# A change to a kernel

A Trainium2 kernel in raw Bass. Each change is traced through the code before it is run; then its result is given, and at the end why.

## The inputs

From the reference program:

~~~python
D_MODEL = 1024
BATCH = 1
SEQ = 1024
DEPTH = 2
CHUNK = 64
HEAD_DIM = 64
A_HEADS = 8
A_LEFT_CHUNKS = 8
A_BAND = (A_LEFT_CHUNKS + 1) * CHUNK
A_MAX_REL = 128
A_WIDTH = A_HEADS * HEAD_DIM
B_HEADS = 8
B_KV_HEADS = 2
B_WINDOW = 128
B_LEFT_CHUNKS = B_WINDOW // CHUNK - 1
B_BAND = (B_LEFT_CHUNKS + 1) * CHUNK
B_WIDTH = B_HEADS * HEAD_DIM
B_KV_WIDTH = B_KV_HEADS * HEAD_DIM
D_FF = ((8 * D_MODEL // 3 + 255) // 256) * 256
ROPE_THETA = 10000.0
EPS = 1e-6
NEG_INF = -1e30
IN_WIDTH = 3 * A_WIDTH + B_WIDTH + 2 * B_KV_WIDTH + 2 * D_MODEL
kernel_name = "hybrid_chunk_relbias_swa_sink_gated"
_drawn_inputs = setup_inputs
def setup_inputs(seed: int = 0) -> dict:
    key = jax.random.key(seed)
    ks = jax.random.split(key, 14)
    f32 = jnp.float32
    nrm = lambda k, shape, sc: jax.random.normal(k, shape, f32) * sc
    return {
        "x": nrm(ks[0], (BATCH, SEQ, D_MODEL), 1.0),
        "g_mix": 1.0 + nrm(ks[1], (DEPTH, D_MODEL), 0.02),
        "w_in": nrm(ks[2], (DEPTH, D_MODEL, IN_WIDTH), D_MODEL ** -0.5),
        "b_gate": nrm(ks[3], (DEPTH, 2 * D_MODEL), 0.01),
        "rel_table": nrm(ks[4], (DEPTH, 2 * A_MAX_REL + 1, A_HEADS), 0.5),
        "sinks": nrm(ks[5], (DEPTH, B_HEADS), 0.5),
        "w_branch_a": nrm(ks[6], (DEPTH, A_WIDTH, D_MODEL), A_WIDTH ** -0.5),
        "w_branch_b": nrm(ks[7], (DEPTH, B_WIDTH, D_MODEL), B_WIDTH ** -0.5),
        "w_out": nrm(ks[8], (DEPTH, D_MODEL, D_MODEL), D_MODEL ** -0.5),
        "g_ffn": 1.0 + nrm(ks[9], (DEPTH, D_MODEL), 0.02),
        "w_gate_up": nrm(ks[10], (DEPTH, D_MODEL, 2 * D_FF), D_MODEL ** -0.5),
        "w_down": nrm(ks[11], (DEPTH, D_FF, D_MODEL), D_FF ** -0.5),
        "g_final": 1.0 + nrm(ks[12], (D_MODEL,), 0.02),
    }
def setup_inputs(seed=0):
    import zlib
    import numpy as np
    out = dict(_drawn_inputs(seed))
    spreads = {}
    factors = {'g_mix': 8.0, 'b_gate': 8.0, 'sinks': 8.0, 'g_ffn': 2.674, 'g_final': 2.888}
    for name, (base, spread) in spreads.items():
        noise = np.random.default_rng([zlib.crc32(name.encode()), seed]).standard_normal(out[name].shape)
        drawn = base * np.exp(spread * noise) if base else spread * noise
        out[name] = __import__('jax').numpy.asarray(drawn.astype(out[name].dtype))
    for name, factor in factors.items():
        out[name] = (out[name] * factor).astype(out[name].dtype)
    return out
~~~

## The kernel

This version passes the check below. Parts that the changes do not touch are left out, as marked.

~~~python
from contextlib import ExitStack
import concourse.bass as bass
from concourse import mybir
F32 = mybir.dt.float32
F32R = mybir.dt.float32r
ALU = mybir.AluOpType
ACT = mybir.ActivationFunctionType
P = 128
SEQ = 1024
D = 1024
DEPTH = 2
KT = D // P
HALF = 512
NHALF = SEQ // HALF
CHUNK = 64
HD = 64
HEADS = 8
FIRST_PIECE = 2 * P
NPROBS = 3
NSTAT = 8
GROUPS = 4
NBLK = SEQ // P
A_BLOCKS = 5
A_COLS = A_BLOCKS * P
# ... lines 25 to 32 left out
PRODUCTS = 7
# ... lines 34 to 51 left out
IN_GATES = 3
GATE_TILES = 2 * (KT - IN_GATES)
LIN_TILES = 2 + 4 * GROUPS + 3 * KT + KT
TILES = GATE_TILES + 2 * KT
GATE_HALVES = NHALF * GATE_TILES
# ... lines 57 to 59 left out
UNITS_PER_GROUP = 4 * NBLK
UNITS = GROUPS * UNITS_PER_GROUP
PHASE = UNITS_PER_GROUP // 2
PHASES = 2 * GROUPS
IN_TILES = (("qa", 0), ("ka", 0), ("va", 0), ("vb", 0), ("kb", 0), ("qb", 0)) + tuple(
    kind for g in range(1, GROUPS) for kind in (("qa", g), ("ka", g), ("va", g), ("qb", g))) + tuple(
    ("gate", which) for n in range(IN_GATES) for which in range(2))
QKV_PAIRS = len(IN_TILES) // 2 - IN_GATES
IN_PAIRS = len(IN_TILES) // 2
IN_STEPS = PRODUCTS * IN_PAIRS
IN_FIRST = ((0, 2, 1, 3, 4, 5, 6), (0, 1, 3, 4, 2, 5, 6))
IN_ORDER = tuple(tuple((q, i) for i in first for q in range(2)) + tuple((q, i) for q in range(2, IN_PAIRS) for i in range(PRODUCTS))
                 for first in IN_FIRST)
# ... lines 73 to 90 stand in the diff
    if kind == "gate":
        return gate_tile(t - 2 * QKV_PAIRS)
    if g == 0:
        return ("qa", "ka", "kb", "vb", "qb", "va").index(kind)
    return 2 + 4 * g + ("qa", "ka", "qb", "va").index(kind)
def gate_tile(t):
    first = 2 * QKV_PAIRS
    n, which = divmod(t, 2)
    return first + which + (0 if n == 0 else 3 * n - 1 if n < KT - 1 else LIN_TILES - KT - 2 - first)
def lin_tile(t):
    first = 2 * QKV_PAIRS
    if t < GATE_TILES:
        return gate_tile(2 * IN_GATES + t)
    n = t - GATE_TILES
# ... lines 105 to 117 stand in the diff
FILL_A = ((3, 3, 3, 3, 2, 2, 2, 2, 2, 2, 2, 2, 1, 1, 1, 1), (2, 1, 1, 1, 1, 1, 1, 0, 1, 0, 1, 0, 1, 0, 1, 0))
FILL_B = (18, 18, 18, 14)
def fill_rate(s):
    phase, r = divmod(s, PHASE)
    g = phase // 2
    if phase % 2 == 0:
        return FILL_A[min(g, 1)][r]
# ... lines 125 to 130 stand in the diff
FILL_END.update({i: s for s in range(UNITS) for i, k in fill_steps(s) if k == KT - 1})
FILL_START = {0: -1}
FILL_START.update({i // NHALF: s for s in range(UNITS) for i, k in fill_steps(s) if k == 0 and i % NHALF == 0})
def unit(u):
    g, r = divmod(u, UNITS_PER_GROUP)
    return "AB"[r // PHASE], g, r % 2, r % PHASE // 2
def number_b(u):
    g, r = divmod(u, UNITS_PER_GROUP)
    return g * PHASE + r - PHASE + 1
def raw_slot(t):
    return 1 if t <= GATE_TILES + 1 else t % 2
def raw_uses(t):
    return sum(raw_slot(other) == raw_slot(t) for other in range(t + 1))
# ... lines 144 to 184 left out
def build(nc, x_t, w_lin, w_gu, w_dn_a, w_dn_b, gains, gate_bias, rel, sink_in, rope_in, consts_in, out_t):
    ctx = ExitStack()
    with ctx:
        def sem(name):
            return ctx.enter_context(nc.semaphore(name))
# ... lines 190 to 195 left out
        RING, TAB = R + 72 * KB, R + 96 * KB
        x_sb = at("x_sb", [P, KT, SEQ], F32, X)
        x_dram = nc.dram_tensor("x_saved", (P, KT, SEQ), F32, kind="Internal").ap()
        in_dram = nc.dram_tensor("in_saved", (2 * IN_PAIRS, NHALF, P, HALF), F32, kind="Internal").ap()
# ... lines 200 to 215 left out
        ka_hi = [at(f"ka_hi{e}", [P, SEQ], F32R, 32 * KB + 4 * KB * e) for e in range(2)]
        ka_lo = [at(f"ka_lo{e}", [P, SEQ], F32R, 40 * KB + 4 * KB * e) for e in range(2)]
        kb_hi = [at(f"kb_hi{e}", [P, SEQ], F32R, 160 * KB + 4 * KB * e) for e in range(2)]
        kb_lo = [at(f"kb_lo{e}", [P, SEQ], F32R, 53 * KB + 4 * KB * e) for e in range(2)]
        va = at("va", [P, NBLK, P], F32, 132 * KB)
        vb = at("vb", [P, NBLK, P], F32, 106 * KB)
        stage = [at(f"stage{i}", [P, HALF], F32, 140 * KB + 2 * KB * i) for i in range(2)]
# ... lines 223 to 267 left out
        rope = at("rope", [P, 2, SEQ], F32, TAB)
        ident = at("ident", [P, P], F32, TAB + 8 * KB)
# ... lines 270 to 279 left out
        ps = ctx.enter_context(nc.psum_tensor("ps", [P, 8, HALF], F32))
        flat = ps[:, :, :].rearrange("p b n -> p (b n)")
# ... lines 282 to 293 stand in the diff
            return x_sb[:, k, 0:HALF], x_sb[:, k, HALF:SEQ], x_sb[:, XK + k, 0:HALF], x_sb[:, XK + k, HALF:SEQ]
        def turned_sum(L, k):
# ... lines 296 to 376 left out
        stage_loaded = [sem("stage_loaded0"), sem("stage_loaded1")]
        swap_loaded = sem("swap_loaded")
        logit_kept = [sem("logit_kept0"), sem("logit_kept1")]
        gates_past = sem("gates_past")
# ... lines 381 to 387 stand in the diff
        rope_loaded = sem("rope_loaded")
        rope_step = sem("rope_step")
        rope_ready = sem("rope_ready")
        v_turned = sem("v_turned")
        v_ready = sem("v_ready")
# ... lines 393 to 395 left out
        scores_free = sem("scores_free")
        turned = sem("turned")
        turned_ready = sem("turned_ready")
# ... lines 399 to 404 left out
        pair_ready = sem("pair_ready")
# ... lines 406 to 487 left out
        def _(sp):
            sp.dma_start(gain[:, :, :], gains).then_inc(gain_loaded, 16)
            def load(L, t):
                slot = raw_slot(t)
                if t == 0:
                    sp.wait_ge(in_done, in_number(L, IN_PAIRS - 1, 1))
                elif t <= GATE_TILES + 1:
                    sp.wait_ge(tile_ready, L * TILES + t)
                elif t == GATE_TILES + 2:
                    for kept in logit_kept:
                        sp.wait_ge(kept, 16 * (L + 1) * (GATE_HALVES // 2))
                else:
                    sp.wait_ge(tile_ready, L * TILES + t - 1)
                src = w_lin[L * LIN_TILES + lin_tile(t)]
                sp.dma_start(w_raw[slot][:, :, :].rearrange("p k n -> p (k n)"), src).then_inc(tile_loaded[slot], 16)
# ... lines 503 to 507 left out
            def load_in_tile(L, q, t):
                src = w_lin[L * LIN_TILES + in_tile(2 * q + t)]
                dst = w_quarter[q][:, 2 * t:2 * t + 2, :, :].rearrange("p b k n -> p (b k n)")
                sp.dma_start(dst, src).then_inc(in_loaded[q] if t else in_early[q], 16)
            def first_x(j):
                for k in range(XK):
                    rows, cols = k + XK * (j // 2), slice(j % 2 * HALF, (j % 2 + 1) * HALF)
                    sp.dma_start(x_sb[:, rows, cols], x_t[:, rows, cols]).then_inc(x_loaded[j], 16)
# ... lines 516 to 527 left out
            def keep_in(L, q, j):
# ... lines 529 to 532 left out
                if q < QKV_PAIRS:
                    dst = in_dram[2 * q + j // 2, 1 - j % 2]
                else:
                    dst = gate_dram[q - QKV_PAIRS, 1 - j % 2, j // 2]
# ... lines 537 to 552 stand in the diff
                        sp.wait_ge(rope_sum, L * ROPES + rank(c))
                    for quad in range(4):
                        other = quad ^ 1
                        sp.dma_start(swapped[32 * quad:32 * quad + 32, :], in_dram[t, half, 32 * other:32 * other + 32, :]) \
                          .then_inc(swap_loaded, 16)
# ... lines 558 to 561 left out
            def load_gates(L, n, half):
                if n == 0:
                    sp.wait_ge(scores_done, (L + 1) * UNITS)
                elif n == 1:
                    sp.wait_ge(rope_ready, (L + 1) * ROPES)
# ... lines 567 to 574 left out
            def load_up(L, q):
                j = L * 2 * FF_TILES + 2 * tile_of_up(q)
                src = w_gu[bass.ds(j, 2)].rearrange("t p n -> p t n")
# ... lines 578 to 581 left out
                sp.dma_start(up_raw[q % 2][:, :, :, :].rearrange("p (t b) k n -> p t (b k n)", t=2), src).then_inc(up_loaded[q % 2], 16)
# ... lines 583 to 623 left out
            for L in range(DEPTH):
                if L == 0:
                    load_first(0)
                    for dst, src in ((ident[:, :], consts_in[:, 0:P]), (b_mask[:, :], consts_in[:, P:P + B_COLS]),
                                     (gbias[:, :], gate_bias), (sinks[:, :], sink_in)):
                        sp.dma_start(dst, src).then_inc(consts_loaded, 16)
# ... lines 630 to 640 left out
                load(L, 0)
                keep_in(L, IN_PAIRS - 1, 0)
                load_half(L, 0)
                load_half(L, 1)
                keep_in(L, IN_PAIRS - 1, 3)
                load_half(L, 2)
                keep_in(L, IN_PAIRS - 1, 2)
# ... lines 648 to 653 stand in the diff
                for s in range(UNITS + 3):
                    for c in range(CONV_AHEAD, len(CONV)):
                        if s == load_at(c):
                            load_half(L, c)
# ... lines 658 to 667 stand in the diff
                load(L, GATE_TILES + 1)
                for i in range(FILL_HALVES, GATE_HALVES):
                    keep_logit(L, i)
                load(L, GATE_TILES + 2)
                load(L, GATE_TILES + 3)
                for n in range(2, KT):
                    for half in range(NHALF):
                        load_gates(L, n, half)
                    load(L, GATE_TILES + 2 + n)
                for n in range(2, KT):
                    load(L, TILES - KT + n)
# ... lines 679 to 732 left out
        def _(pe):
# ... lines 734 to 740 left out
            def tokens(half):
                return slice(half * HALF, (half + 1) * HALF)
# ... lines 743 to 786 left out
            def last_spread(half):
# ... lines 788 to 791 left out
                mm.then_inc(rstd_done, 1)
            def project(L, q, i):
# ... lines 794 to 809 left out
                for k in range(XK):
                    if q == 0:
                        pe.wait_ge(in_op_made, op_number(L, i, k))
                    mm = product(out, up_hi[s % PRODUCTS][:, k, :], up_lo[s % PRODUCTS][:, k, :], in_hi[i][:, k, :], in_lo[i][:, k, :],
                                 k == 0 and i in (0, 1, 4), k == XK - 1)
                mm.then_inc(in_done, 1)
            def project_all(L):
                for s, (q, i) in enumerate(IN_ORDER[min(L, 1)]):
# ... lines 818 to 820 left out
                    if L > 0 and s == 9:
# ... lines 822 to 851 stand in the diff
                    mm = pe.matmul(out[:, c:d], q[:, queries], k_lo[:, k0 + c:k0 + d], start=False, stop=True)
                mm.then_inc(scores_done, 1)
            def turn(L, u):
                mixer, g, e, p = unit(u)
# ... lines 856 to 863 stand in the diff
                    mm = pe.transpose(t_ps[:, j * P:(j + 1) * P], probs[u % NPROBS][:, (first + j) * P:(first + j + 1) * P],
                                      ident[:, :])
                mm.then_inc(turned, 1)
            def weigh(L, u):
                mixer, g, e, p = unit(u)
                nb = key_blocks(mixer, p)
# ... lines 870 to 876 stand in the diff
                    pe.wait_ge(head_free, n - 1)
                for j in range(nb):
                    mm = pe.matmul(o_ps[n % 2][:, e * HD:(e + 1) * HD], probs_t[u % 2][:, j * P:(j + 1) * P], v[:, p + 1 - nb + j, e * HD:(e + 1) * HD],
                                   start=(j == 0), stop=(j == nb - 1))
                mm.then_inc(head_done, 1)
# ... lines 882 to 889 stand in the diff
                t, half = divmod(i, NHALF)
# ... lines 891 to 899 left out
                mm = three(bank(i % 2), t % 2, k, h, low, k == 0, k == KT - 1, half == 0 and k == 0)
                if k == KT - 1:
                    mm.then_inc(gate_done, 1)
            def last_gates(L):
                t = GATE_TILES - 1
                for part in range(2):
                    for half in range(NHALF):
# ... lines 907 to 910 left out
                        for j in range(XK):
                            k = j if part else XK + j
                            h, low = h_block(k, half)
                            mm = three(bank(half), t % 2, k, h, low, part == 0 and j == 0, part == 1 and j == XK - 1,
                                       part == 0 and half == 0 and j == 0)
                        if part == 1:
                            mm.then_inc(gate_done, 1)
                    if part == 0:
                        mm.then_inc(gates_past, 1)
            def attention(L):
# ... lines 921 to 923 left out
                for s in range(UNITS + 4):
                    if s < UNITS:
                        scores(L, s)
                    steps = fill_steps(s)
# ... lines 928 to 933 stand in the diff
                    if 3 <= s < UNITS + 3:
# ... lines 935 to 942 stand in the diff
                    pe.wait_ge(mix_ready, L * NHALF * KT + NHALF * n + half + 1)
                    for which in range(2):
                        for k in range(XK):
# ... lines 946 to 948 left out
                            mm = three(bank(4 + 2 * half + which), n % 2, j, o_hi[j][:, tokens(half)], o_lo[j][:, tokens(half)],
                                       k == 0, k == XK - 1, half == 0 and which == 0 and k == 0)
                    mm.then_inc(branch_done, 1)
            def project_out(L, n):
                s = n % 2
                pe.wait_ge(tile_ready, L * TILES + TILES - KT + n + 1)
                for half in range(NHALF):
                    pe.wait_ge(x_mid, L * NHALF * KT + NHALF * n + half + 1)
                    for k in range(KT):
                        if n == 0:
                            pe.wait_ge(m_ready, L * MIX_PARTS + NHALF * k + half + 1)
                        mm = three(bank(2 * s + half), s, k, m_hi[:, k, tokens(half)], m_lo[:, k, tokens(half)],
                                   k == 0, k == KT - 1, half == 0 and k == 0)
                    mm.then_inc(out_proj_done, 1)
# ... lines 963 to 1031 left out
        def _(act):
            def tokens(half):
                return slice(half * HALF, (half + 1) * HALF)
# ... lines 1035 to 1094 left out
            def square_in(L, j):
# ... lines 1096 to 1107 left out
                act.activation(sq_buffer(L, j)[:, :], src, ACT.Square).then_inc(sq_ready, 1)
            def save_x(L, quarter):
                rows, cols = slice(quarter // 2 * XK, quarter // 2 * XK + XK), tokens(quarter % 2)
                act.wait_ge(*quarter_made(L, quarter, XK - 1))
                act.dma_start(x_dram[:, rows, cols], x_sb[:, rows, cols]).then_inc(x22_saved if quarter == 3 else x_saved, 16)
            def rms(n):
                act.wait_ge(col_done, n + 2)
                act.activation(rms_col[:, :], bank(5 if n % 2 else 1)[:, 0:NBLK], ACT.Sqrt, bias=eps[:, :], scale=1.0 / D).then_inc(rms_ready, 1)
            def take_rstd(n):
                act.wait_ge(rstd_done, n + 1)
                first = 6 * HALF if n % 2 else 0
                act.activation(rstd[:, :], flat[:, first:first + SEQ], ACT.Copy).then_inc(rstd_ready, 1)
            def load_rel(L, g):
                for e in range(2):
                    for r in range(2):
                        rows, cols = slice(r * 64, r * 64 + 64), slice(r * 64, r * 64 + 9 * CHUNK)
                        act.dma_start(rel_sb[rows, e, cols], rel[L * HEADS + 2 * g + e, rows, cols]).then_inc(rel_loaded, 16)
# ... lines 1125 to 1131 stand in the diff
                        act.wait_ge(in_kept[2], in_kept_at(L, 1))
                        if L > 0:
# ... lines 1134 to 1159 stand in the diff
                act.wait_ge(rope_sum, L * ROPES + rank(c) + 1)
                if kind == "qb" and g > 0 and half == 0:
                    act.wait_ge(scores_done, L * UNITS + g * UNITS_PER_GROUP)
                for e in range(2):
                    rows, others = slice(e * HD, (e + 1) * HD), slice((1 - e) * HD, (2 - e) * HD)
                    if kind == "qb":
                        op = act.activation(qbs[e][rows, cols], stage[c % 2][rows, :], ACT.Copy)
                    else:
# ... lines 1168 to 1180 stand in the diff
                c0, c1 = score_columns(mixer, p)
                act.wait_ge(scores_free, L * UNITS + u + 2)
                st = stat[:, u % NSTAT, :]
                buf = probs[u % NPROBS]
                if mixer == "B":
                    sink = sinks[:, bass.ds(L * HEADS + g + GROUPS * e, 1)]
                    act.activation(st[:, 4:5], sink, ACT.Exp, bias=st[:, 0:1])
                act.activation(buf[:, c0:c1], buf[:, c0:c1], ACT.Exp, bias=st[:, 0:1], scale=-1.0, accum_out=st[:, 3:4]).then_inc(softened, 1)
            def take_turned(L, u):
                mixer, _, _, p = unit(u)
                cols = key_blocks(mixer, p) * P
                act.wait_ge(turned, L * UNITS + u + 1)
                if u >= 2:
                    act.wait_ge(head_done, L * UNITS + u - 1)
                act.activation(probs_t[u % 2][:, 0:cols], t_ps[:, 0:cols], ACT.Copy).then_inc(turned_ready, 1)
            def take_pair(L, u):
                mixer, g, _, p = unit(u)
# ... lines 1198 to 1202 left out
                tile = g + (GROUPS if mixer == "B" else 0)
                act.activation(x_sb[:, tile, p * P:(p + 1) * P], p_ps, ACT.Copy).then_inc(pair_ready, 1)
            def attention(L):
                if L == 0:
# ... lines 1207 to 1214 stand in the diff
                        take_turned(L, s - 2)
                    if s >= 4 and s % 2 == 1:
                        take_pair(L, s - 4)
                    if s < UNITS:
                        soften(L, s)
# ... lines 1220 to 1232 stand in the diff
                        double_keys(L, c)
            def split_o(L):
                act.wait_ge(pair_ready, (L + 1) * (UNITS // 2))
                for j in range(KT):
                    if j == XK:
                        act.wait_ge(gates_past, L + 1)
                    act.activation(o_hi[j][:, :], x_sb[:, j, :], ACT.Copy).then_inc(o_hi_ready, 1)
            def open_gates(L, n, half):
                act.wait_ge(gate_loaded[n % 2], 32 * (L * XK + n // 2 + 1))
                for which in range(2):
                    act.activation(gated[n % 2][:, which, half, :], gated[n % 2][:, which, half, :], ACT.Sigmoid,
                                   bias=gbias[:, L * 2 * KT + which * KT + n:L * 2 * KT + which * KT + n + 1]).then_inc(gate_ready, 1)
            def raise_mix(L, n, half):
                act.wait_ge(mix_ready, L * NHALF * KT + NHALF * n + half + 1 + 2)
                act.activation(m_hi[:, n, tokens(half)], gated[n % 2][:, 0, half, :], ACT.Copy).then_inc(m_hi_ready, 1)
# ... lines 1248 to 1256 left out
            def keep_last(L, half):
                act.wait_ge(x_mid, L * NHALF * KT + NHALF * (KT - 1) + half + 1 + 4)
                act.dma_start(x_dram[:, KT - 1, tokens(half)], x_sb[:, KT - 1, tokens(half)]).then_inc(x_kept_late[1 + half], 16)
# ... lines 1260 to 1545 left out
        def _(dve):
            def tokens(half):
                return slice(half * HALF, (half + 1) * HALF)
# ... lines 1549 to 1782 left out
            def rest_of_in(L):
                for q in range(2, IN_PAIRS):
                    for i in range(PRODUCTS):
# ... lines 1786 to 1793 left out
                        if q == IN_PAIRS - 1 and i == 4:
                            prepare(L)
# ... lines 1796 to 1801 stand in the diff
                    dve.tensor_copy(sumsq[:, :], squares[:, :]).then_inc(sum_ready, 1)
# ... lines 1803 to 1808 left out
            def prepare(L):
# ... lines 1810 to 1816 left out
                last.then_inc(masks_made, 1)
# ... lines 1818 to 1837 stand in the diff
                kind, g, half = CONV[c]
# ... lines 1839 to 1845 stand in the diff
            def add_half(L, c):
                n = rank(c)
                dve.wait_ge(rope_step, 2 * (L * ROPES + n + 1))
                dve.tensor_tensor(stage[c % 2][:, :], stage[c % 2][:, :], swapped[:, :], ALU.add).then_inc(rope_sum, 1)
            def row_max(L, u):
                mixer, g, e, p = unit(u)
                c0, c1 = score_columns(mixer, p)
                if mixer == "A":
                    if u % UNITS_PER_GROUP == 0:
                        dve.wait_ge(rel_loaded, (L * GROUPS + g + 1) * 64)
                    bias = rel_sb[:, e, A_COLS - c1:A_COLS]
                else:
                    bias = b_mask[:, c0:c1]
                st = stat[:, u % NSTAT, :]
                buf = probs[u % NPROBS]
                if u >= NPROBS:
                    dve.wait_ge(turned, L * UNITS + u - NPROBS + 1)
                if c0 % P and u % PHASE < 2 + NPROBS:
# ... lines 1864 to 1870 stand in the diff
                st = stat[:, u % NSTAT - 1:u % NSTAT + 1, :]
                dve.wait_ge(softened, L * UNITS + u + 1)
                total = st[:, :, 3:4]
                if mixer == "B":
                    total = st[:, :, 5:6]
                    dve.tensor_tensor(total, st[:, :, 3:4], st[:, :, 4:5], ALU.add).then_inc(total_ready, 1)
                    dve.wait_ge(total_ready, L * (UNITS // 4) + (number_b(u) + 1) // 2)
                dve.reciprocal(st[:, :, 6:7], total).then_inc(inverse_ready, 1)
            def take_heads(L, u):
                n = L * (UNITS // 2) + u // 2
                dve.wait_ge(head_done, L * UNITS + u + 1)
                dve.wait_ge(inverse_ready, n + 1)
                if u >= 4:
                    dve.wait_ge(pair_turned, n - 1)
                inverse = stat[:, u % NSTAT - 1:u % NSTAT + 1, 6:7].to_broadcast([P, 2, HD])
                dve.tensor_tensor(o_tok[:, n % 2, :].rearrange("p (e d) -> p e d", e=2),
                                  o_ps[n % 2].rearrange("p (e d) -> p e d", e=2), inverse, ALU.mult).then_inc(head_free, 1)
            def scale_logit(L, i, b):
                t, half = divmod(i, NHALF)
                dve.wait_ge(gate_done, L * GATE_HALVES + i + 1)
                before = L * (GATE_HALVES // 2) + i // 2
                if before > 0:
# ... lines 1893 to 1911 stand in the diff
                        turn_half(L, c)
                    for c in conv_at(s - 1, "kb", "qb"):
                        add_half(L, c)
# ... lines 1915 to 1920 stand in the diff
                    dve.tensor_tensor(o_lo[j][:, :], x_sb[:, j, :], o_hi[j][:, :], ALU.subtract).then_inc(o_ready, 1)
# ... lines 1922 to 1930 left out
            def lower_mix(L, n, half):
                dve.wait_ge(m_hi_ready, L * MIX_PARTS + NHALF * n + half + 1)
                dve.tensor_tensor(m_lo[:, n, tokens(half)], gated[n % 2][:, 0, half, :], m_hi[:, n, tokens(half)],
                                  ALU.subtract).then_inc(m_ready, 1)
            def residual(n, half, src, signal):
                dve.tensor_tensor(x_sb[:, n, tokens(half)], src, x_sb[:, n, tokens(half)], ALU.add).then_inc(signal, 1)
            def lower_op(L, i, p, src, value):
                dve.wait_ge(op_raised, L * BUILT + value)
                dve.tensor_tensor(op_lo[i][:, p, :], src, op_hi[i][:, p, :], ALU.subtract).then_inc(op_made, 1)
            def mix_pair(L, p, j, x11, x12, x21, x22):
# ... lines 1941 to 1947 left out
                dve.tensor_tensor(out, a, b, ALU.subtract).then_inc(op_mixed, 1)
# ... lines 1949 to 2280 left out
def kernel(x, g_mix, w_in, b_gate, rel_table, sinks, w_branch_a, w_branch_b, w_out, g_ffn, w_gate_up, w_down, g_final):
# ... lines 2282 to 2291 left out
    A, B = HEADS * HD, HEADS * HD
# ... lines 2293 to 2322 left out
    index = np.clip(np.arange(P)[:, None] + far - np.arange(A_COLS)[None, :], -128, 128) + 128
    rel = np.moveaxis(rel_table[:, index, :], 3, 1).reshape(DEPTH * HEADS, P, A_COLS)
    half = HD // 2
# ... lines 2326 to 2328 left out
    rope = np.stack([np.tile(cos, (4, 1)), np.concatenate([-sin, sin, -sin, sin])], axis=1).astype(np.float32)
# ... lines 2330 to 2347 left out
~~~

## The check

Each version is built for the chip and then run in the instruction-level simulator with its race detector on. The run must end, and the outputs must be finite and agree with the reference within bounds. A version can fail by a data race, a semaphore race, a deadlock, NaN or inf, wrong values, a read of memory that it has not written, or a refusal by the build. The simulator fills memory that was never written with NaN and refuses most reads of bytes that still belong to an earlier tile.

## Change 1, to the kernel above

~~~diff
--- before.py
+++ after.py
@@ -73,18 +73,20 @@
 IN_OPS = 4 * (PRODUCTS + 1)
 IN_MIXED = 16
 IN_SUMS = 4 * XK
-CONV_AHEAD = 4
-CONV = (("qa", 0, 0), ("ka", 0, 0), ("qa", 0, 1), ("ka", 0, 1), ("va", 0, 0), ("kb", 0, 0), ("va", 0, 1), ("qb", 0, 0),
-        ("kb", 0, 1), ("vb", 0, 0), ("qb", 0, 1), ("vb", 0, 1)) + tuple(
-    item for g in range(1, GROUPS) for item in tuple((kind, g, half) for half in range(NHALF) for kind in ("qa", "ka", "va"))
+CONV_AHEAD = 6
+KEYS = ("ka0", "ka1")
+CONV = (("qa", 0, 0), ("ka0", 0, 0), ("ka1", 0, 0), ("qa", 0, 1), ("ka0", 0, 1), ("ka1", 0, 1), ("va", 0, 0), ("kb", 0, 0),
+        ("va", 0, 1), ("qb", 0, 0), ("kb", 0, 1), ("vb", 0, 0), ("qb", 0, 1), ("vb", 0, 1)) + tuple(
+    item for g in range(1, GROUPS) for item in tuple((kind, g, half) for half in range(NHALF) for kind in ("qa",) + KEYS + ("va",))
     + (("qb", g, 0), ("qb", g, 1)))
-CONV_START = (-9, -9, -9, -1, 1, 3, 5, 8, 12, 14, 18, 18, 24, 25, 28, 29, 31, 33, 36, 39) + tuple(
-    g * UNITS_PER_GROUP - PHASE + r for g in range(2, GROUPS) for r in (2, 4, 6, 8, 10, 12, PHASE + 2, PHASE + 6))
-CONV_SPAN = {"plain": 2, "value": 0, "rope": 3}
-CONV_CLASS = {"qa": "plain", "ka": "plain", "va": "value", "vb": "value", "kb": "rope", "qb": "rope"}
+CONV_START = (-9,) * CONV_AHEAD + (1, 3, 5, 8, 12, 14, 18, 18, 24, 25, 28, 29, 32, 33, 36, 38, 40, 43) + tuple(
+    g * UNITS_PER_GROUP - PHASE + r for g in range(2, GROUPS) for r in (2, 3, 6, 7, 10, 11, 14, 16, 18, 22))
+CONV_SPAN = {"query": 2, "key": 1, "value": 1, "rope": 3}
+CONV_CLASS = {"qa": "query", "ka0": "key", "ka1": "key", "va": "value", "vb": "value", "kb": "rope", "qb": "rope"}
 ROPES = NHALF * (1 + GROUPS)
-VALUES = NHALF * (1 + GROUPS)
-PLAINS = NHALF * 2 * GROUPS
+V_PARTS = 2
+VALUES = V_PARTS * NHALF * (1 + GROUPS)
+PLAINS = NHALF * 3 * GROUPS
 MIX_PARTS = NHALF * KT
 def in_tile(t):
     kind, g = IN_TILES[t]
@@ -105,13 +107,19 @@
     if n < KT:
         return first + 4 + 3 * n if n < KT - 2 else LIN_TILES - KT - 4 + n - KT + 2
     return LIN_TILES - KT + OUT_ORDER[n - KT]
+def of_kind(c):
+    kind = CONV_CLASS[CONV[c][0]]
+    return "plain" if kind in ("query", "key") else kind
 def rank(c):
-    return sum(CONV_CLASS[kind] == CONV_CLASS[CONV[c][0]] for kind, _, _ in CONV[:c])
+    return sum(of_kind(other) == of_kind(c) for other in range(c))
+def stage_loads(c):
+    return sum(2 if CONV[other][0] in KEYS else 1 for other in range(c % 2, c + 1, 2))
+STAGE_LOADS = tuple(stage_loads(len(CONV) - 2 + slot) for slot in range(2))
 def load_at(c):
     if c < CONV_AHEAD:
         return 0
-    ropes = [b for b in range(c) if CONV_CLASS[CONV[b][0]] == "rope"]
-    after = CONV_START[ropes[-1]] + 2 if ropes and CONV_CLASS[CONV[c][0]] == "rope" else 0
+    ropes = [b for b in range(c) if of_kind(b) == "rope"]
+    after = CONV_START[ropes[-1]] + 2 if ropes and of_kind(c) == "rope" else 0
     return max(CONV_START[c - 2] + CONV_SPAN[CONV_CLASS[CONV[c - 2][0]]] + 1, load_at(c - 1), after)
 def conv_at(s, *kinds):
     return [c for c, start in enumerate(CONV_START) if start == s and CONV[c][0] in kinds]
@@ -125,6 +133,8 @@
     return FILL_B[g] * (r + 1) // PHASE - FILL_B[g] * r // PHASE
 def fill_before(s):
     return FILL_FIRST + sum(fill_rate(j) for j in range(s))
+def values_before(s):
+    return sum(CONV_START[c] + part < s for c in range(len(CONV)) if of_kind(c) == "value" for part in range(V_PARTS))
 def fill_steps(s):
     return [divmod(j, KT) for j in range(fill_before(s), fill_before(s + 1))] if 0 <= s < UNITS else []
 FILL_END = {i: -1 for i in range(FILL_FIRST // KT)}
@@ -282,12 +292,13 @@
         def bank(b):
             return ps[:, b, :]
         t_ps = flat[:, 4 * HALF:4 * HALF + A_COLS]
-        p_ps = bank(5)[:, 2 * P:3 * P]
+        p_ps = bank(7)[:, 2 * P:3 * P]
         o_ps = [bank(6)[:, P * i:P * (i + 1)] for i in range(2)]
-        def s_ps(cols):
-            start = 2 * HALF + (FIRST_PIECE if cols > HALF else 0)
+        def s_ps(u, cols):
+            mixer, _, _, _ = unit(u)
+            start = (2 + u % 2) * HALF if mixer == "B" else 2 * HALF + (FIRST_PIECE if cols > HALF else 0)
             return flat[:, start:start + cols]
-        v_ps = bank(7)
+        v_ps = bank(7)[:, 0:2 * P]
         def gain_at(n, k):
             return gain[:, n, k:k + 1]
         def corners(k):
@@ -381,7 +392,6 @@
         gate_loaded = [sem("gate_loaded0"), sem("gate_loaded1")]
         plain_hi_ready = sem("plain_hi_ready")
         plain_ready = sem("plain_ready")
-        ka_doubled = sem("ka_doubled")
         kb_doubled = sem("kb_doubled")
         rope_sum = sem("rope_sum")
         rope_hi_ready = sem("rope_hi_ready")
@@ -537,16 +547,23 @@
                 sp.dma_start(dst, in_finished(q, j)).then_inc(in_kept[j], 16)
             def load_half(L, c):
                 kind, g, half = CONV[c]
-                t = IN_TILES.index((kind, g))
+                t = IN_TILES.index((kind[:2], g))
                 if c < 2:
                     sp.wait_ge(in_done, in_number(L, IN_PAIRS - 1, 3))
-                else:
-                    before = CONV_CLASS[CONV[c - 2][0]]
-                    done, each = {"plain": (plain_ready, PLAINS), "value": (v_turned, VALUES), "rope": (rope_ready, ROPES)}[before]
-                    sp.wait_ge(done, L * each + rank(c - 2) + 1)
+                elif of_kind(c - 2) == "plain":
+                    sp.wait_ge(plain_ready, L * PLAINS + rank(c - 2) + 1)
+                elif of_kind(c - 2) == "value":
+                    sp.wait_ge(v_turned, L * VALUES + V_PARTS * (rank(c - 2) + 1))
+                else:
+                    sp.wait_ge(rope_ready, L * ROPES + rank(c - 2) + 1)
                 sp.wait_ge(in_kept[2 * (t % 2) + 1 - half], in_kept_at(L, t // 2))
-                sp.dma_start(stage[c % 2][:, :], in_dram[t, half]).then_inc(stage_loaded[c % 2], 16)
-                if CONV_CLASS[kind] == "rope":
+                if kind in KEYS:
+                    e = KEYS.index(kind)
+                    for rows in (slice(0, HD), slice(HD, P)):
+                        sp.dma_start(stage[c % 2][rows, :], in_dram[t, half, e * HD:(e + 1) * HD, :]).then_inc(stage_loaded[c % 2], 16)
+                else:
+                    sp.dma_start(stage[c % 2][:, :], in_dram[t, half]).then_inc(stage_loaded[c % 2], 16)
+                if of_kind(c) == "rope":
                     if rank(c) == 0:
                         sp.wait_ge(in_done, (L + 1) * IN_STEPS)
                     else:
@@ -648,6 +665,8 @@
                 load_half(L, 3)
                 keep_in(L, IN_PAIRS - 1, 1)
                 load(L, 1)
+                load_half(L, 4)
+                load_half(L, 5)
                 for j in (0, 2, 3):
                     sp.wait_ge(in_kept[j], in_kept_at(L, IN_PAIRS - 1))
                 sp.dma_start(rope[:, :, :], rope_in).then_inc(rope_loaded, 16)
@@ -658,10 +677,9 @@
                     for i in range(FILL_HALVES):
                         if FILL_END[i] + 2 == s:
                             keep_logit(L, i)
-                    for t in range(2, GATE_TILES):
+                    for t in range(2, GATE_TILES + 1):
                         if FILL_START[t - 2] + 2 == s:
                             load(L, t)
-                load(L, GATE_TILES)
                 for n in range(2):
                     for half in range(NHALF):
                         load_gates(L, n, half)
@@ -822,30 +840,30 @@
                         sum_columns(2 * L)
                     if s == 10:
                         spread_rstd(2 * L)
-            def turn_values(L, c):
-                n = rank(c)
-                pe.wait_ge(stage_loaded[c % 2], 16 * (L * (len(CONV) // 2) + c // 2 + 1))
+            def turn_values(L, c, part):
+                n = L * VALUES + V_PARTS * rank(c) + part
+                pe.wait_ge(stage_loaded[c % 2], 16 * (L * STAGE_LOADS[c % 2] + stage_loads(c)))
                 if n > 0:
-                    pe.wait_ge(v_ready, L * VALUES + n)
-                for j in range(4):
-                    mm = pe.transpose(v_ps[:, j * P:(j + 1) * P], stage[c % 2][:, j * P:(j + 1) * P], ident[:, :])
+                    pe.wait_ge(v_ready, n)
+                for j in range(2):
+                    mm = pe.transpose(v_ps[:, j * P:(j + 1) * P], stage[c % 2][:, (2 * part + j) * P:(2 * part + j + 1) * P], ident[:, :])
                 mm.then_inc(v_turned, 1)
             def scores(L, u):
                 mixer, g, e, p = unit(u)
                 if mixer == "A":
                     if u % PHASE in (0, PHASE // 2):
-                        pe.wait_ge(ka_doubled, L * NHALF * GROUPS + NHALF * g + p // 4 + 1)
+                        pe.wait_ge(plain_ready, L * PLAINS + rank(CONV.index(("ka1", g, p // 4))) + 1)
                     q, k_hi, k_lo = qs[e], ka_hi[e], ka_lo[e]
                 else:
                     if u % PHASE in (0, PHASE // 2):
                         pe.wait_ge(kb_doubled, NHALF * L + p // 4 + 1)
                         pe.wait_ge(rope_ready, L * ROPES + rank(CONV.index(("qb", g, p // 4))) + 1)
                     q, k_hi, k_lo = qbs[e], kb_hi[e], kb_lo[e]
-                pe.wait_ge(scores_free, L * UNITS + u + 1)
+                pe.wait_ge(scores_free, L * UNITS + u + (0 if mixer == "B" and u % PHASE > 0 else 1))
                 c0, c1 = score_columns(mixer, p)
                 cols = c1 - c0
                 k0 = (p + 1) * P - cols
-                out = s_ps(cols)
+                out = s_ps(u, cols)
                 queries = slice(p * P, (p + 1) * P)
                 for c, d in ((0, cols),) if cols <= HALF else ((0, FIRST_PIECE), (FIRST_PIECE, cols)):
                     pe.matmul(out[:, c:d], q[:, queries], k_hi[:, k0 + c:k0 + d], start=True, stop=False)
@@ -856,8 +874,6 @@
                 pe.wait_ge(softened, L * UNITS + u + 1)
                 if u > 0:
                     pe.wait_ge(turned_ready, L * UNITS + u)
-                if u >= 4 and u % 2 == 0:
-                    pe.wait_ge(pair_ready, L * (UNITS // 2) + u // 2 - 1)
                 nb = key_blocks(mixer, p)
                 first = 0 if mixer == "A" else 2 - nb
                 for j in range(nb):
@@ -870,7 +886,7 @@
                 v = va if mixer == "A" else vb
                 if u % PHASE in (0, PHASE // 2):
                     c = CONV.index(("va", g, p // 4) if mixer == "A" else ("vb", 0, p // 4))
-                    pe.wait_ge(v_ready, L * VALUES + rank(c) + 1)
+                    pe.wait_ge(v_ready, L * VALUES + V_PARTS * (rank(c) + 1))
                 pe.wait_ge(turned_ready, L * UNITS + u + 1)
                 n = L * (UNITS // 2) + u // 2
                 if e == 0 and n > 1:
@@ -882,8 +898,7 @@
             def turn_pair(L, u):
                 n = L * (UNITS // 2) + u // 2
                 pe.wait_ge(head_free, n + 1)
-                pe.wait_ge(turned_ready, L * UNITS + min(u + 2, UNITS))
-                if u > 1:
+                if n > 0:
                     pe.wait_ge(pair_ready, n)
                 pe.transpose(p_ps, o_tok[:, n % 2, :], ident[:, :]).then_inc(pair_turned, 1)
             def gate_step(L, i, k):
@@ -928,6 +943,8 @@
                     for i, k in steps[:1]:
                         gate_step(L, i, k)
                     if s >= 4 and s % 2 == 1 and s - 4 < UNITS:
+                        if values_before(s) > 0:
+                            pe.wait_ge(v_ready, L * VALUES + values_before(s))
                         turn_pair(L, s - 4)
                     if 2 <= s < UNITS + 2:
                         turn(L, s - 2)
@@ -935,8 +952,11 @@
                         weigh(L, s - 3)
                     for i, k in steps[1:]:
                         gate_step(L, i, k)
-                    for c in conv_at(s, "va", "vb"):
-                        turn_values(L, c)
+                    for part in range(V_PARTS):
+                        for c in conv_at(s - part, "va", "vb"):
+                            if s > 4:
+                                pe.wait_ge(pair_ready, L * (UNITS // 2) + (s - 3) // 2)
+                            turn_values(L, c, part)
             def branches(L, n):
                 pe.wait_ge(tile_ready, L * TILES + GATE_TILES + n + 1)
                 for half in range(NHALF):
@@ -1125,7 +1145,7 @@
             def raise_half(L, c):
                 kind, g, half = CONV[c]
                 cols = slice(half * HALF, (half + 1) * HALF)
-                act.wait_ge(stage_loaded[c % 2], 16 * (L * (len(CONV) // 2) + c // 2 + 1))
+                act.wait_ge(stage_loaded[c % 2], 16 * (L * STAGE_LOADS[c % 2] + stage_loads(c)))
                 if kind == "qa":
                     if g == 0 and half == 0:
                         act.wait_ge(in_split, (L + 1) * IN_STEPS)
@@ -1134,26 +1154,21 @@
                             act.wait_ge(x_saved, 48 * L)
                     elif half == 0:
                         act.wait_ge(scores_done, L * UNITS + (g - 1) * UNITS_PER_GROUP + PHASE)
-                for e in range(2):
-                    rows, others = slice(e * HD, (e + 1) * HD), slice((1 - e) * HD, (2 - e) * HD)
-                    if kind == "qa":
+                if kind == "qa":
+                    for e in range(2):
+                        rows = slice(e * HD, (e + 1) * HD)
                         op = act.activation(qs[e][rows, cols], stage[c % 2][rows, :], ACT.Copy)
-                    else:
-                        act.activation(ka_hi[e][rows, cols], stage[c % 2][rows, :], ACT.Copy)
-                        op = act.activation(ka_hi[e][others, cols], stage[c % 2][rows, :], ACT.Copy)
+                else:
+                    op = act.activation(ka_hi[KEYS.index(kind)][:, cols], stage[c % 2][:, :], ACT.Copy)
                 op.then_inc(plain_hi_ready, 1)
             def double_keys(L, c):
                 kind, g, half = CONV[c]
                 cols = slice(half * HALF, (half + 1) * HALF)
-                if kind == "ka":
-                    act.wait_ge(plain_ready, L * PLAINS + rank(c) + 1)
-                else:
-                    act.wait_ge(rope_ready, L * ROPES + rank(c) + 1)
+                act.wait_ge(rope_ready, L * ROPES + rank(c) + 1)
                 for e in range(2):
                     rows, others = slice(e * HD, (e + 1) * HD), slice((1 - e) * HD, (2 - e) * HD)
-                    k = (ka_lo if kind == "ka" else kb_lo)[e]
-                    op = act.activation(k[others, cols], k[rows, cols], ACT.Copy)
-                op.then_inc(ka_doubled if kind == "ka" else kb_doubled, 1)
+                    op = act.activation(kb_lo[e][others, cols], kb_lo[e][rows, cols], ACT.Copy)
+                op.then_inc(kb_doubled, 1)
             def raise_turned(L, c):
                 kind, g, half = CONV[c]
                 cols = slice(half * HALF, (half + 1) * HALF)
@@ -1168,13 +1183,14 @@
                         act.activation(kb_hi[e][rows, cols], stage[c % 2][rows, :], ACT.Copy)
                         op = act.activation(kb_hi[e][others, cols], stage[c % 2][rows, :], ACT.Copy)
                 op.then_inc(rope_hi_ready, 1)
-            def take_values(L, c):
+            def take_values(L, c, part):
                 kind, g, half = CONV[c]
-                act.wait_ge(v_turned, L * VALUES + rank(c) + 1)
-                if kind == "va" and g > 0 and half == 0:
+                act.wait_ge(v_turned, L * VALUES + V_PARTS * rank(c) + part + 1)
+                if kind == "va" and g > 0 and half == 0 and part == 0:
                     act.wait_ge(head_done, L * UNITS + (g - 1) * UNITS_PER_GROUP + PHASE)
                 v = vb if kind == "vb" else va
-                act.activation(v[:, 4 * half:4 * half + 4, :], v_ps.rearrange("p (b d) -> p b d", d=P),
+                first = 4 * half + 2 * part
+                act.activation(v[:, first:first + 2, :], v_ps.rearrange("p (b d) -> p b d", d=P),
                                ACT.Copy).then_inc(v_ready, 1)
             def soften(L, u):
                 mixer, g, e, p = unit(u)
@@ -1207,8 +1223,6 @@
                     act.wait_ge(consts_loaded, 4 * 16)
                 for c in range(1, CONV_AHEAD):
                     raise_half(L, c)
-                    if c == 1:
-                        double_keys(L, c)
                 for s in range(UNITS + 4):
                     g, r = divmod(s, UNITS_PER_GROUP)
                     if 2 <= s < UNITS + 2:
@@ -1220,13 +1234,11 @@
                     if r == PHASE + 1 and g < GROUPS - 1:
                         act.wait_ge(scores_free, L * UNITS + s)
                         load_rel(L, g + 1)
-                    for c in conv_at(s, "qa", "ka"):
-                        if c >= CONV_AHEAD:
-                            raise_half(L, c)
-                    for c in conv_at(s - 3, "ka"):
-                        double_keys(L, c)
-                    for c in conv_at(s - 1, "va", "vb"):
-                        take_values(L, c)
+                    for c in conv_at(s, "qa", *KEYS):
+                        raise_half(L, c)
+                    for part in range(V_PARTS):
+                        for c in conv_at(s - 1 - part, "va", "vb"):
+                            take_values(L, c, part)
                     for c in conv_at(s - 2, "kb", "qb"):
                         raise_turned(L, c)
                     for c in conv_at(s - 4, "kb"):
@@ -1796,6 +1808,7 @@
                             lower_half(L, 0)
                         if q == IN_PAIRS - 1 and i == 5:
                             lower_half(L, 1)
+                            lower_half(L, 2)
             def add_squares(n, pos):
                 dve.wait_ge(sq_ready, sq_base(n) + pos + 1)
                 if pos == 0:
@@ -1818,20 +1831,23 @@
                 dve.wait_ge(masks_made, L + 1)
             def lower_half(L, c, parts=(0, 1)):
                 kind, g, half = CONV[c]
-                turned = CONV_CLASS[kind] == "rope"
+                turned = of_kind(c) == "rope"
                 if turned:
                     dve.wait_ge(rope_hi_ready, L * ROPES + rank(c) + 1)
                 else:
                     dve.wait_ge(plain_hi_ready, L * PLAINS + rank(c) + 1)
                 src = stage[c % 2]
+                if kind in KEYS:
+                    k = KEYS.index(kind)
+                    dve.tensor_tensor(ka_lo[k][:, tokens(half)], src[:, :], ka_hi[k][:, tokens(half)], ALU.subtract).then_inc(plain_ready, 1)
+                    return
                 for e in parts:
                     rows, others = slice(e * HD, (e + 1) * HD), slice((1 - e) * HD, (2 - e) * HD)
                     if kind in ("qa", "qb"):
                         q = (qbs if turned else qs)[e]
                         op = dve.tensor_tensor(q[others, tokens(half)], src[rows, :], q[rows, tokens(half)], ALU.subtract)
                     else:
-                        hi, lo = ((kb_hi, kb_lo) if turned else (ka_hi, ka_lo))
-                        op = dve.tensor_tensor(lo[e][rows, tokens(half)], src[rows, :], hi[e][rows, tokens(half)], ALU.subtract)
+                        op = dve.tensor_tensor(kb_lo[e][rows, tokens(half)], src[rows, :], kb_hi[e][rows, tokens(half)], ALU.subtract)
                 if e == 1:
                     op.then_inc(rope_ready if turned else plain_ready, 1)
             def turn_half(L, c):
@@ -1839,7 +1855,7 @@
                 n = rank(c)
                 if n == 0:
                     dve.wait_ge(rope_loaded, 16 * (L + 1))
-                dve.wait_ge(stage_loaded[c % 2], 16 * (L * (len(CONV) // 2) + c // 2 + 1))
+                dve.wait_ge(stage_loaded[c % 2], 16 * (L * STAGE_LOADS[c % 2] + stage_loads(c)))
                 dve.tensor_tensor(stage[c % 2][:, :], stage[c % 2][:, :], rope[:, 0, tokens(half)], ALU.mult).then_inc(rope_step, 1)
                 dve.wait_ge(swap_loaded, 64 * (L * ROPES + n + 1))
                 dve.tensor_tensor(swapped[:, :], swapped[:, :], rope[:, 1, tokens(half)], ALU.mult).then_inc(rope_step, 1)
@@ -1864,7 +1880,7 @@
                     dve.memset(buf[:, 0:c0], 0.0)
                 wait_apart(dve, scores_done, L * UNITS + u + 1)
                 least = 3e38 if mixer == "A" else less_sinks[:, bass.ds(L * HEADS + g + GROUPS * e, 1)]
-                dve.tensor_tensor_reduce(buf[:, c0:c1], s_ps(c1 - c0), bias, -1.0, least,
+                dve.tensor_tensor_reduce(buf[:, c0:c1], s_ps(u, c1 - c0), bias, -1.0, least,
                                          ALU.add, ALU.min, st[:, 0:1]).then_inc(scores_free, 1)
             def invert_pair(L, u):
                 mixer, g, e, p = unit(u)
@@ -1893,19 +1909,16 @@
                     dve.wait_ge(logit_kept[i % 2], 16 * before)
                 dve.tensor_tensor(logit[i % 2][:, :], bank(b), rstd[:, tokens(half)], ALU.mult).then_inc(logit_ready, 1)
             def attention(L):
-                for c in range(2, CONV_AHEAD):
+                for c in range(3, CONV_AHEAD):
                     lower_half(L, c)
                 for s in range(UNITS + 5):
                     if s < UNITS:
                         row_max(L, s)
-                    if s % 2 == 0 and 1 <= s <= UNITS:
-                        invert_pair(L, s - 1)
-                    if s % 2 == 0 and 3 <= s < UNITS + 3:
-                        take_heads(L, s - 3)
+                    for c in conv_at(s - 1, *KEYS):
+                        lower_half(L, c)
                     for e in range(2):
-                        for c in conv_at(s - 1 - e, "qa", "ka"):
-                            if c >= CONV_AHEAD:
-                                lower_half(L, c, (e,))
+                        for c in conv_at(s - 1 - e, "qa"):
+                            lower_half(L, c, (e,))
                     for c in conv_at(s - 3, "kb", "qb"):
                         lower_half(L, c)
                     for c in conv_at(s, "kb", "qb"):
@@ -1915,6 +1928,10 @@
                     for i in range(FILL_HALVES):
                         if FILL_END[i] == s - 1:
                             scale_logit(L, i, i % 2)
+                    if s % 2 == 0 and 1 <= s <= UNITS:
+                        invert_pair(L, s - 1)
+                    if s % 2 == 0 and 3 <= s < UNITS + 3:
+                        take_heads(L, s - 3)
             def split_o(L):
                 for j in range(KT):
                     dve.wait_ge(o_hi_ready, L * KT + j + 1)
~~~

### Trace

1. Hunks in order, no judgement.
- Constants: CONV_AHEAD 6, each `ka` item split into `ka0` and `ka1`, new CONV_START and CONV_SPAN, V_PARTS 2, VALUES 20, PLAINS 24.
- `stage_loads`, `STAGE_LOADS`: count DMAs per stage slot. `values_before(s)`: counts value parts issued before step s.
- PSUM: `p_ps` moves from bank 5 to bank 7, `s_ps` for mixer B alternates banks 2 and 3, `v_ps` shrinks to 256 columns of bank 7.
- SP: `load_half` uses two half-row DMAs for keys; two more early loads; gate loads move into the loop.
- PE: `turn_values` in parts, `scores` waits on `plain_ready` and B's relaxed `scores_free`, `turn` and `turn_pair` lose waits, `attention` gains a `v_ready` wait and a `pair_ready` wait.
- ACT: `raise_half` with full-height key copies, `double_keys` for kb only, `take_values` in parts.
- DVE: `lower_half` in one instruction for keys, reordered attention loop.

2. Table lengths. CONV has 14 + 3*(2*4+2) = 44 items. CONV_START has 6 + 18 + 2*10 = 44. Items: 6 = va half 0 at step 1, 7 = kb at 3, 8 = va half 1 at 5, 9 = qb at 8, 11 = vb at 14, 13 = vb at 18. For g=1, 14 = qa at 24, 15 = ka0 at 25, 16 = ka1 at 28. Plains are 3 per half and group: 3*2*4 = 24, matching PLAINS. Value items number 2 + 8 = 10, times 2 parts = 20, matching VALUES. These counts close.

3. Stage counts. Slot 1 holds c = 1 (ka0, two DMAs), 3 (qa, one), 5 (ka1, two). `stage_loads(3)` = 3, and c=3 waits for 48. The DMA of c=5 is issued only after `plain_ready` covers c=3, so its increments cannot fill that wait. The two key DMAs cover rows 0-63 and 64-127 of stage, each from the same 64 head rows, so both halves hold head e. `ka_hi[e]` and `ka_lo[e]` are then written on all 128 rows, the same content that doubling gave. Closed.

4. Does B's alternating bank let PE overwrite unread scores? `soften` for u waits `scores_free` u+2, so the count starts one ahead. A wait for u means row_max(u-2) has finished. At u=17, unit 15 (A, banks 2-3) is done, unit 16 uses bank 2, unit 17 uses bank 3. At u=18, unit 16 is done. At u=16 and at u=32 the wait is u+1, so all earlier readers are done. PE writes one bank while DVE reads the other, and the Trainium skill's PSUM page forbids overlap only within one bank and quadrant. Closed.

5. `p_ps` has left bank 5, so `turn_pair` no longer needs `turned_ready`, and `turn` no longer needs `pair_ready`: `t_ps` covers bank 4 and columns 0-127 of bank 5, which ACT reads alone and which `turn` guards with `turned_ready` u. Bank 7 now holds both `p_ps` (columns 256-383) and `v_ps` (0-255), so PE writes to one must not meet ACT reads of the other. The new waits are meant to order that. The write side in `turn_values`: at s=6 it waits `pair_ready` (6-3)//2 = 1, the pair transposed at s=5. That read is ordered.

6. The other side: `if values_before(s) > 0: pe.wait_ge(v_ready, L * VALUES + values_before(s))` before `turn_pair(L, s - 4)`. Does ACT reach those takes before it needs this same pair? Layer 0, s=5: value parts with start + part < 5 are c=6 parts 0 and 1, at 1 and 2, so the count is 2. ACT takes them with `conv_at(s - 1 - part, ...)`: part 0 at s=2, part 1 at s=3. ACT is past both before its s=5. PE passes and issues `turn_pair(1)`.

7. s=7 by hand. `values_before(7)`: c=6 gives 1 and 2, c=8 gives 5 and 6, all below 7, so PE waits `v_ready` >= 4. PE issued c=8 part 0 at s=5 and part 1 at s=6. ACT takes part 0 at s=6 and part 1 at s - 1 - 1 = 5, that is at s=7. The fourth increment is therefore late in ACT's step 7. ACT's step 7 in printed order: `take_turned(L, 5)`, then `if s >= 4 and s % 2 == 1: take_pair(L, s - 4)`, which is `take_pair(L, 3)`, then `soften(L, 7)`, and only afterwards the loop over parts with `take_values`.

8. What does `take_pair(L, 3)` need? It copies `p_ps` for the pair of units 2 and 3. PE writes that pair in `turn_pair(L, 3)`, with `.then_inc(pair_turned, 1)`, at PE's s=7, behind the `v_ready` wait. The wait inside `take_pair` stands in left-out lines 1198 to 1202; but the copy's data exists only after that transpose, and `pair_turned` is the semaphore that signals it. The printed `pair_ready` increment must follow the real copy. So PE waits for v_ready = 4, ACT can raise it only after take_pair(3), and take_pair(3) waits for pair_turned = 2, which PE raises only after its wait.

9. Could something else raise `v_ready` to 4? Its only printed increment is in `take_values`, one per part, and c=6 gives 2 and c=8 part 0 gives 3. ScalarE's queue is strict FIFO in the Trainium skill's PSUM page, so the take cannot overtake the copy. L*VALUES is 0 in layer 0, so there is no slack from earlier increments. The cycle stands on every schedule.

10. Remaining places, briefly. DVE at s=26 runs `lower_half` of ka0 (c=15, `conv_at(s - 1, *KEYS)`) before the second part of qa (c=14). `plain_ready` reaches 7 with ka0's increment, while the load of c=16 into stage[0] waits for rank(14)+1 = 7. The last qa read of stage[0] comes one instruction later, so that DMA is not ordered behind it by this wait. Whether another SP wait orders it lies partly in left-out lines. This sits at steps 26-27, far beyond step 7.

11. Ranking. The step 26 race is real on the printed lines but is reached only if step 7 is passed. The step 7 cycle between PE and ACT is certain and comes first. The forecast is a hang in the first layer's attention, at the transposition of the second head pair.

Verdict before the run: it deadlocks (chance of passing: 4 in 100).

### Result

The version deadlocked.

~~~text
DeadlockException: Deadlock detected!
simulate(): machine quiescent with 13 timeline(s) still parked — deadlock:
  Core 0: PE waits for ACT, ACT waits for PE.
  Core 0: PE is stuck at I-4665 (EventSemaphore, just before kernel.py:903): v_ready (Sem158) is 3 and must be >= 4. ACT I-19407 (Activation, kernel.py:1193) would add 1, but comes 4 instructions after I-19400, where ACT is stuck; 36 more instructions would add to it.
  Core 0: ACT is stuck at I-19400 (EventSemaphore, just before kernel.py:1211): turned (Sem163) is 5 and must be >= 6. PE I-4671 (Matmult, kernel.py:880) would add 1, but comes 5 instructions after I-4665, where PE is stuck; 250 more instructions would add to it.
  Core 0: DVE is stuck at I-24661 (EventSema
~~~

## Trying a fix

Steps 7 and 8 found it: PE, at `v_ready` 3 of 4, precedes `turn_pair`; ACT sticks even earlier, in `take_turned(L, 5)`, at `turned` 5 of 6. Take each part in its issuing step, keeping bank 7 exclusive. Step 10's `plain_ready` inversion recurs for every group; keys follow queries.

~~~diff
--- before.py
+++ after.py
@@ -1238,5 +1238,5 @@
                         raise_half(L, c)
                     for part in range(V_PARTS):
-                        for c in conv_at(s - 1 - part, "va", "vb"):
+                        for c in conv_at(s - part, "va", "vb"):
                             take_values(L, c, part)
                     for c in conv_at(s - 2, "kb", "qb"):
@@ -1915,9 +1915,9 @@
                     if s < UNITS:
                         row_max(L, s)
-                    for c in conv_at(s - 1, *KEYS):
-                        lower_half(L, c)
                     for e in range(2):
                         for c in conv_at(s - 1 - e, "qa"):
                             lower_half(L, c, (e,))
+                    for c in conv_at(s - 1, *KEYS):
+                        lower_half(L, c)
                     for c in conv_at(s - 3, "kb", "qb"):
                         lower_half(L, c)
~~~

At PE step 7 the fourth `v_ready` comes from ACT step 6, whose take needs only PE step 6. PE's end of a step needs at most `take_pair` of that step, which precedes the take, so no cycle closes. At DVE step 26 qa now raises `plain_ready` to 7 before ka0 raises it to 8. The risk is a fault in the changed early loads, layer 1 or a left-out wait that the hang hid. Chance of passing: 77 in 100.

The patched version passed the check.

The run confirms the cure of the hang: the `v_ready` wait that keeps bank 7 exclusive stays. It was not run on a chip. ACT gives up one step of slack before each take. No run tested the hunk for the keys alone, so it is not proven. "Step 10's `plain_ready` inversion recurs for every group" is too wide: it recurs in both halves of groups 1 to 3, while group 0 is lowered in order.

## Why change 1 failed

The rule comes from the code: a wait must not need an instruction that its raiser reaches only after something the waiter issues later. Before the change `p_ps` lay in bank 5, and `turn_pair` had no wait on `v_ready`, so a take one step late closed no cycle. The Trainium skill's PSUM page makes ScalarE's queue strict FIFO, so ACT cannot take the value early. A chip would hang too.

The trace in hindsight. The forecast was right. Steps 6 to 9 decided it: the wait for 4, the three earlier increments and ACT's late fourth take match the message. Step 1 is wrong in one item, "gate loads move into the loop": only `load(L, GATE_TILES)` moves there, and the `load_gates` calls stay after the loop. Step 7 lists `take_turned(L, 5)`, yet step 8 closes the cycle through the later `take_pair(L, 3)`, a path that would close it too but is not where ACT parks. Step 8 rested on left-out lines for the `pair_turned` wait. The result settles that nothing else raises `v_ready` to 4. Step 10's second fault was never reached: the failing version hung first, and the patched version has the qa loop before the keys loop. Whether another SP wait would have hidden it is open.

To carry over. When a wait on another engine's counter is added inside a software-pipelined loop, compute the awaited count at each step where it changes. Then check that the engine raising it does so before its own first wait that needs, directly or through another engine, something the waiting engine issues after the added wait.
